# A change to a kernel

A Trainium2 kernel in Tile. Each change is traced through the code before it is run; then its result is given, and at the end why.

## The inputs

From the reference program:

~~~python
D_MODEL = 2048
BATCH = 1
SEQ = 256
DEPTH = 2
N_A_LAYERS = DEPTH // 2
N_B_LAYERS = DEPTH - N_A_LAYERS
SSM_EXPAND = 2
D_INNER = SSM_EXPAND * D_MODEL
SSM_HEAD_DIM = 64
SSM_HEADS = D_INNER // SSM_HEAD_DIM
SSM_GROUPS = 8
SSM_HEADS_PER_GROUP = SSM_HEADS // SSM_GROUPS
SSM_STATE = 128
CONV_K = 4
SSD_CHUNK = 256
CONV_DIM = D_INNER + 2 * SSM_GROUPS * SSM_STATE
A_IN_DIM = D_INNER + CONV_DIM + SSM_HEADS
GNORM_GROUPS = SSM_GROUPS
ATT_HEADS = 16
ATT_HEAD_DIM = D_MODEL // ATT_HEADS
ATT_WIDTH = ATT_HEADS * ATT_HEAD_DIM
B_IN_DIM = 2 * ATT_WIDTH
KV_DIM = 2 * ATT_WIDTH
MOBA_BLOCK = 256
MOBA_TOPK = 3
Q_CHUNK = 32
ROPE_THETA = 10000.0
EPS = 1e-5
kernel_name = "yoco_mamba2_moba_hybrid"
_drawn_inputs = setup_inputs
def setup_inputs(seed: int = 0) -> dict:
    key = jax.random.key(seed)
    ks = jax.random.split(key, 20)
    f32 = jnp.float32
    def nrm(k, shape, scale):
        return jax.random.normal(k, shape, f32) * scale
    def gain(k, shape):
        return 1.0 + 0.01 * jax.random.normal(k, shape, f32)
    dt = jnp.exp(jax.random.uniform(ks[5], (N_A_LAYERS, SSM_HEADS), f32)
                 * (math.log(0.1) - math.log(0.001)) + math.log(0.001))
    dt_bias = dt + jnp.log(-jnp.expm1(-dt))
    return {
        "x": jax.random.normal(ks[0], (BATCH, SEQ, D_MODEL), f32),
        "a_norm_g": gain(ks[1], (N_A_LAYERS, D_MODEL)),
        "a_w_in": nrm(ks[2], (N_A_LAYERS, D_MODEL, A_IN_DIM), D_MODEL ** -0.5),
        "a_conv_w": nrm(ks[3], (N_A_LAYERS, CONV_K, CONV_DIM), CONV_K ** -0.5),
        "a_conv_b": nrm(ks[4], (N_A_LAYERS, CONV_DIM), 0.01),
        "a_dt_bias": dt_bias,
        "a_A_log": jnp.log(jax.random.uniform(ks[6], (N_A_LAYERS, SSM_HEADS), f32, 1.0, 16.0)),
        "a_D": 1.0 + 0.1 * jax.random.normal(ks[7], (N_A_LAYERS, SSM_HEADS), f32),
        "a_gnorm_g": gain(ks[8], (N_A_LAYERS, D_INNER)),
        "a_w_out": nrm(ks[9], (N_A_LAYERS, D_INNER, D_MODEL), D_INNER ** -0.5),
        "kv_norm_g": gain(ks[10], (D_MODEL,)),
        "w_kv": nrm(ks[11], (D_MODEL, KV_DIM), D_MODEL ** -0.5),
        "b_norm_g": gain(ks[12], (N_B_LAYERS, D_MODEL)),
        "b_w_in": nrm(ks[13], (N_B_LAYERS, D_MODEL, B_IN_DIM), D_MODEL ** -0.5),
        "b_w_out": nrm(ks[14], (N_B_LAYERS, ATT_WIDTH, D_MODEL), ATT_WIDTH ** -0.5),
        "final_norm_g": gain(ks[15], (D_MODEL,)),
    }
def setup_inputs(seed=0):
    import zlib
    import numpy as np
    out = dict(_drawn_inputs(seed))
    spreads = {}
    factors = {'a_norm_g': 5.022,
     'a_conv_b': 5.757,
     'a_gnorm_g': 7.993,
     'kv_norm_g': 8.0,
     'b_norm_g': 8.0,
     'final_norm_g': 166.176,
     'a_D': 12.813}
    for name, (base, spread) in spreads.items():
        noise = np.random.default_rng([zlib.crc32(name.encode()), seed]).standard_normal(out[name].shape)
        drawn = base * np.exp(spread * noise) if base else spread * noise
        out[name] = __import__('jax').numpy.asarray(drawn.astype(out[name].dtype))
    for name, factor in factors.items():
        out[name] = (out[name] * factor).astype(out[name].dtype)
    return out
~~~

## The kernel

This version passes the check below. Parts that the changes do not touch are left out, as marked.

~~~python
import math
from contextlib import ExitStack
import concourse.bass as bass
import concourse.tile as tile
from concourse import mybir
from concourse._compat import with_exitstack
from concourse.masks import make_identity
F32 = mybir.dt.float32
F32R = mybir.dt.float32r
I32 = mybir.dt.int32
AF = mybir.ActivationFunctionType
OP = mybir.AluOpType
P = 128
L = 256
D = 2048
DI = 4096
CONV = 6144
NIN = 10304
G = 8
NH = 16
NEG = -1.0e30
EPS = 1e-5
RAW_BUFS = 4
HI_BUFS = 5
LOOK = 3
MAIN_BANKS = 4
LAG = 1500.0
MARGIN = 750.0
MARGIN_PE = 3000.0
ORDER = "B0 d0 C0 x0 z0 x1 z1 z3 x2 B1 z2 x3 o0 o1 C1 x4 o2 z4 x5 z5 o3 x6 z6 o10 x7 o11 o12 o21 z7 o23 o13 o22 o20 p0 p1 p2 p3".split()
LOAD = 4700.0
WRITE = 5000.0
READ = 7000.0
CALM = 7000.0
STREAM = "z7"
LULL = 1500.0
CROSS = 180.0
class Slots:
    def __init__(self, pool, sizes, banks=None):
        self.pool, self.banks, self.held = pool, banks, {}
        self.shape = {t: shape for t, (shape, _) in sizes.items()}
        self.idle = {t: list(range(n)) for t, (_, n) in sizes.items()}
    def free(self, tag):
        return len(self.idle[tag])
    def make(self, tag, i):
        return self.pool.tile(self.shape[tag], F32, name=tag, tag=f"{tag}{i}", bufs=1)
    def take(self, tag):
        assert self.idle[tag], tag
        i = self.idle[tag].pop(0)
        t = self.make(tag, i)
        self.held[t.tensor.name, t.offset] = tag, i
        if self.banks is not None:
            self.banks.add(t.tensor.name)
        return t
    def give(self, key):
        tag, i = self.held.pop(key)
        self.idle[tag].append(i)
class Parts(Slots):
    def __init__(self, pool, tag, place, shape, n):
        super().__init__(pool, {tag: (shape, n)})
        self.place, self.n, self.tile = place, n, None
    def make(self, tag, i):
        if self.tile is None:
            rows, *cols = self.shape[tag]
            self.tile = self.pool.tile([rows, self.n, *cols], F32, name=tag, tag=self.place)
        return self.tile[:, i]
class Clock:
    def __init__(self):
        self.writes, self.reads, self.last, self.banks = {}, {}, 0.0, set()
    def part(self, a):
        if a.tensor.name in self.banks:
            return a.tensor.name, 0, 0
        row = a.ap[0][0]
        first = a.offset % row if row else a.offset
        return a.tensor.name, first, first + sum(step * (n - 1) for step, n in a.ap[1:])
    def after(self, log, part, engine):
        name, lo, hi = part
        return max([end + (engine.latency if by is engine else CROSS) for x, y, end, by in log.get(name, ())
                    if x <= hi and y >= lo], default=0.0)
    def put(self, log, part, end, engine):
        name, lo, hi = part
        log[name] = [e for e in log.get(name, ()) if e[0] < lo or e[1] > hi][-7:] + [(lo, hi, end, engine)]
class Paced:
    def __init__(self, clock, engine, cost, latency):
        self.clock, self.engine, self.cost, self.latency, self.ns = clock, engine, cost, latency, 0.0
    def __getattr__(self, name):
        call = getattr(self.engine, name)
        def run(out, *args, **kw):
            c = self.clock
            ins = [c.part(a) for a in (*args, *kw.values()) if isinstance(a, bass.AP)]
            to = c.part(out)
            start = max([self.ns, c.after(c.writes, to, self), c.after(c.reads, to, self)]
                        + [c.after(c.writes, i, self) for i in ins])
            self.ns = c.last = start + self.cost(name, out, args, kw)
            c.put(c.writes, to, self.ns, self)
            for i in ins:
                c.put(c.reads, i, self.ns, self)
            return call(out, *args, **kw)
        return run
class Side:
    def __init__(self, clock, engines):
        self.gens, self.clock, self.engines = [], clock, engines
    def add(self, gen, ready=None):
        self.gens.append([gen, ready, self.clock.last])
    def advance(self, entry):
        gen, ready, _ = entry
        if ready is not None and not ready():
            return 0
        before = [e.ns for e in self.engines]
        at = 0.0
        try:
            entry[1] = next(gen)
            if isinstance(entry[1], float):
                at, entry[1] = entry[1], None
        except StopIteration:
            self.gens.remove(entry)
        entry[2] = max([entry[2], at] + [e.ns for e, b in zip(self.engines, before) if e.ns > b])
        return 1
    def some(self, most):
        PE = self.engines[0]
        for entry in list(self.gens):
            if most <= 0 or any(e.ns > PE.ns + LAG for e in self.engines):
                return
            if entry[2] <= PE.ns - (MARGIN_PE if getattr(entry[1], "pe", False) else MARGIN):
                most -= self.advance(entry)
    def step(self):
        return sum([self.advance(entry) for entry in list(self.gens)])
@with_exitstack
def trunk_kernel(ctx: ExitStack, tc: tile.TileContext, x, params, heads, a_w_in, a_w_dt, a_w_out, w_kv, b_w_in,
                 b_w_out, final_norm_g, rope_cs, out):
    nc = tc.nc
    clock = Clock()
    def is_ap(v):
        return isinstance(v, bass.AP)
    def pe_cost(name, out, args, kw):
        n = math.prod(out.shape[1:])
        if name == "transpose":
            return n / 1.2
        if kw["rhs"].dtype == F32R:
            return n / 2.4 + 13.5
        return 4 * n / 2.4 * (0.56 if out.shape[0] == 64 else 1.02)
    def act_cost(name, out, args, kw):
        fixed = 50.0 if args[0].tensor.name in clock.banks else 93.0
        return math.prod(out.shape[1:]) / 1.2 + fixed + 94.0 * sum(
            is_ap(kw.get(k)) for k in ("scale", "bias", "accum_out"))
    def dve_cost(name, out, args, kw):
        n = max(math.prod(a.shape[1:]) for a in (out, *filter(is_ap, args)))
        scalars = {"tensor_scalar": args[1:3], "scalar_tensor_tensor": args[1:2]}.get(name, ())
        return n / 0.96 + 69.0 + 60.0 * sum(map(is_ap, scalars))
    PE = Paced(clock, nc.tensor, pe_cost, 0.0)
    ACT = Paced(clock, nc.scalar, act_cost, 143.0)
    DVE = Paced(clock, nc.vector, dve_cost, 127.0)
    POOL, SP = nc.gpsimd, nc.sync
    def dram(t, offset, ap):
        return bass.AP(tensor=t.tensor, offset=t.offset + offset, ap=ap)
    const = ctx.enter_context(tc.tile_pool(name="const", bufs=1))
    big = ctx.enter_context(tc.tile_pool(name="big", bufs=1))
    wts = ctx.enter_context(tc.tile_pool(name="wts", bufs=RAW_BUFS))
    hbm = ctx.enter_context(tc.tile_pool(name="hbm", bufs=1, space=bass.MemoryType.DRAM))
    psum = ctx.enter_context(tc.tile_pool(name="psum", bufs=1, space=bass.MemoryType.PSUM))
    scratch = ExitStack()
    work = scratch.enter_context(tc.tile_pool(name="ssd", bufs=2, reuse_waits="tile"))
    S = [Slots(work, {"T": ([P, 512], 2), "u": ([P, 4, L], 1), "xs": ([P, 4, L], 4), "xd": ([P, 2, 512], 1),
                      "cb": ([P, 384], 4), "em": ([P, 2, 384], 4), "z": ([P, 1024], 1)})]
    banks = Slots(psum, {"s": ([P, 512], 8 - MAIN_BANKS)}, clock.banks)
    spare = Parts(big, "U", "y5", [P, 1024], 2)
    B = {}
    ctx.enter_context(tc.manual_schedule())
    side = Side(clock, [PE, ACT, DVE])
    def of(tag):
        return next(s for s in (banks, S[0], spare) if tag in s.shape)
    def can(*tags):
        def ready():
            return all(of(t).free(t) >= tags.count(t) for t in tags)
        ready.pe = "s" in tags
        return ready
    def take(tag):
        return of(tag).take(tag)
    freed = []
    def give(*tiles):
        for t in tiles:
            key = t.tensor.name, t.offset
            freed.append((next(s for s in (banks, S[0], spare) if key in s.held), key, clock.last))
    def settle(until):
        for f in [f for f in freed if f[2] <= until]:
            f[0].give(f[1])
            freed.remove(f)
    def force(until):
        settle(math.inf)
        hurry[0] = True
        while not until():
            assert side.step(), "side work waits for itself"
            settle(math.inf)
        hurry[0] = False
    def some(most):
        settle(PE.ns - MARGIN)
        side.some(most)
    def copied(t, begin=0.0, issue=700.0):
        copies[0] = max(PE.ns, copies[0], begin) + issue
        clock.put(clock.writes, clock.part(t), copies[0] + READ, POOL)
        return copies[0] + READ
    hurry = [False]
    quiet = [0.0]
    def lull(more=0.0):
        return hurry[0] or PE.ns >= quiet[0] + more
    def begun_now(begin=0.0):
        quiet[0] = max(PE.ns, quiet[0], begin) + LULL
    def make_room(tag):
        force(can(tag))
    blocks = []
    def block(w, n, ks, operand, form, evac, key):
        blocks.append(dict(w=w, n=n, ks=ks, operand=operand, form=form, evac=evac, key=key))
    units = []
    def lay_out():
        for b in blocks:
            ks = b["ks"][::16 if b["form"] == "dt" else 2]
            if b["form"] == "rows":
                units.extend([(b, k, None) for k in ks[:3]] + [(b, k, j) for j in (0, 1) for k in ks[3:]])
            else:
                units.extend((b, k, None) for k in ks)
        def late(first, n, m):
            i = next(i for i, u in enumerate(units) if u[0] is first)
            p, q = units[i:i + n], units[i + n:i + 2 * n]
            units[i:i + 2 * n] = p[:n - m] + q[:n - m] + p[n - m:] + q[n - m:]
        late(blocks[n_out], 4, 2)
        late(blocks[n_fin], 8, 2)
    RAW, HI, LO = {}, {}, {}
    loads, copies, ended = [0.0], [0.0], {}
    def load(u):
        if u >= len(units) or units[u][2] == 1:
            return
        b, k, _ = units[u]
        if b["form"] == "dt":
            t = wts.tile([P, 16, 64], F32, name="raw_dt", tag="raw")
            SP.dma_start(t.rearrange("p k c -> p (k c)"), b["w"])
        else:
            t = wts.tile([P, 2, 512], F32, name="raw", tag="raw")
            if u:
                SP.dma_start(t.rearrange("p i c -> p (i c)"), b["w"][b["n"], k // 2])
            else:
                for i in range(2):
                    SP.dma_start(t[:, i, :], b["w"][b["n"], 0][:, i * 512:(i + 1) * 512])
        RAW[u] = t
        loads[0] = max(loads[0] + 1200.0, DVE.ns)
        clock.put(clock.writes, clock.part(t), loads[0] + LOAD, SP)
    def split(u):
        b, k, j = units[u]
        if j == 1:
            HI[u], LO[u] = HI.pop(("kept", k)), LO.pop(("kept", k))
            return lambda: None
        t = RAW.pop(u)
        if b["form"] == "dt":
            HI[u] = big.tile([P, 16, P], F32R, name="dtp", tag="y6")
            hi, lo = HI[u][:, :, :64], HI[u][:, :, 64:]
        else:
            hi = wts.tile([P, 2, 512], F32R, name="hi", tag="hi", bufs=HI_BUFS)
            lo = wts.tile([P, 2, 512], F32R, name="lo", tag="lo", bufs=HI_BUFS)
            HI[u], LO[u] = hi, lo
        if j == 0:
            HI["kept", k], LO["kept", k] = hi, lo
        ACT.ns = max(ACT.ns, ended.get(u - HI_BUFS, 0.0))
        if not u:
            def part(i):
                ACT.activation(hi[:, i, :], t[:, i, :], AF.Copy)
                DVE.tensor_sub(lo[:, i, :], t[:, i, :], hi[:, i, :].bitcast(F32))
            return part
        ACT.activation(hi, t, AF.Copy)
        return lambda: DVE.tensor_sub(lo, t, hi.bitcast(F32))
    accs = {}
    def bank(name):
        t = psum.tile([P, 512], F32, name=name, tag="mm", bufs=MAIN_BANKS)
        clock.banks.add(t.tensor.name)
        return t
    def products(u):
        b, k, row = units[u]
        acc = accs.setdefault(id(b), {})
        if b["form"] == "dt":
            ps, w = bank("ps_dt"), HI.pop(u)
            for i in range(16):
                PE.matmul(ps, lhsT=w[:, i, :], rhs=b["operand"](i), start=i == 0, stop=i == 15)
            b["evac"](ps)
            some(4)
            return
        hi, lo, k0, k1 = HI.pop(u), LO.pop(u), b["ks"][0], b["ks"][-1]
        last = k + 1 == k1
        rows = (0, 1) if row is None else (row,)
        for j in rows:
            if k == k0:
                acc[j] = bank("ps")
            for i in range(2):
                xo = b["operand"](k + i)
                first, end = k + i == k0, k + i == k1
                xh, xl = xo[:, j * P:(j + 1) * P], xo[:, L + j * P:L + (j + 1) * P]
                PE.matmul(acc[j], lhsT=xh, rhs=hi[:, i, :], start=first, stop=False)
                PE.matmul(acc[j], lhsT=xl, rhs=hi[:, i, :], start=False, stop=False)
                PE.matmul(acc[j], lhsT=xh, rhs=lo[:, i, :], start=False, stop=end)
                if not end:
                    some(2)
            if last:
                b["evac"](acc[j], j)
            if u < 8:
                next(prep, None)
            some(2)
    turned = [0]
    def turn(ps, t, rows=None):
        if rows is not None:
            ACT.activation(ps, ps, AF.Copy, scale=rows[:, t:t + 1])
        if t == 0:
            make_room("U")
            st["U"] = take("U")
            turned[0] += 1
            st["D"] = hbm.tile([L, 512], F32, name="turned", tag=f"D{turned[0] % 2}")
        make_room("T")
        T, U, D = take("T"), st["U"], st["D"]
        DVE.transpose(T.rearrange("p (q j l) -> p q j l", q=4, j=4), ps.rearrange("p (j q l) -> p q j l", q=4, j=4))
        SP.dma_start(D[t * P:(t + 1) * P, :], T)
        written = DVE.ns + WRITE
        freed.append((S[0], (T.tensor.name, T.offset), written))
        if t:
            for q in range(4):
                src = bass.AP(tensor=D.tensor, offset=D.offset + q * P, ap=[[512, 32], [32 * 512, 8], [1, P]])
                POOL.dma_start(U[32 * q:32 * q + 32].rearrange("p (b c) -> p b c", b=8), src)
            begun_now(written)
            return U, copied(U, written, 4 * 600.0)
        return U, None
    def by_channel(U):
        return U.rearrange("p (b j l) -> p j b l", b=8, j=4)
    def in_32s(a):
        return a.rearrange("p j (b l) -> p j b l", l=32)
    g_a = const.tile([P, 16], F32, name="g_a")
    SP.dma_start(g_a, params[:, :16])
    xl = [big.tile([P, D], F32, name=f"xl{t}", tag=f"y{4 + t}") for t in range(2)]
    xv = x[0].rearrange("(t p) d -> p t d", p=P)
    def load_x(h):
        for t in range(2):
            SP.dma_start(xl[t][:, h * 512:(h + 1) * 512], xv[:, t, h * 512:(h + 1) * 512])
    load_x(0)
    ident = const.tile([P, P], F32, name="ident")
    make_identity(nc, ident)
    par = const.tile([P, 336], F32, name="par")
    POOL.dma_start(par, params[:, 16:])
    dta = const.tile([64, 2], F32, name="dta")
    POOL.dma_start(dta, heads)
    tri = const.tile([P, 384], F32, name="tri", tag="c0")
    POOL.memset(tri, 1.0)
    for c in (0, 256):
        POOL.affine_select(out=tri[:, c:c + P], in_=tri[:, c:c + P], compare_op=OP.is_ge, fill=0.0, base=0,
                           pattern=[[1, P]], channel_multiplier=-1)
    def rsqrt(t, count):
        v, h, y, a = (t[:, i, :] for i in range(4))
        DVE.tensor_scalar(v, v, 1.0 / count, EPS, op0=OP.mult, op1=OP.add)
        if DVE.ns > PE.ns:
            yield
        DVE.tensor_scalar(y.bitcast(I32), v.bitcast(I32), 1, None, op0=OP.logical_shift_right)
        DVE.tensor_scalar(h, v, -0.5, None, op0=OP.mult)
# ... lines 356 to 370 left out
    def root(t, count):
        v, h, y, a = (t[:, i, :] for i in range(4))
        DVE.tensor_scalar(v, v, 1.0 / count, EPS, op0=OP.mult, op1=OP.add)
        ACT.activation(h, v, AF.Sqrt)
        DVE.reciprocal(y, h)
        DVE.tensor_mul(a, y, y)
        DVE.tensor_mul(a, a, v)
        DVE.tensor_scalar(a, a, -0.5, 1.5, op0=OP.mult, op1=OP.add)
        DVE.tensor_mul(y, y, a)
    ones = const.tile([P, 2], F32, name="ones")
    DVE.memset(ones[:, 0:1], 1.0)
    ACT.activation(ones[:, 1:2], ones[:, 0:1], AF.Sqrt)
    ss = const.tile([P, 2, 4], F32, name="ss")
    early = big.tile([P, 2, 1024], F32, name="early", tag="y6")
    DVE.memset(early[:, 0, 512:512 + P], 1.0)
    warm = take("s")
    def warm_up():
        w = early[:, 0, 512:512 + P]
        PE.matmul(warm.rearrange("p (a c) -> p a c", a=4), lhsT=w, rhs=w[:, None, :].to_broadcast([P, 4, P]),
                  start=True, stop=True)
    warm_up()
    warm_up()
    nt = const.tile([P, 4, 2], F32, name="r0")
    r0 = nt[:, 2, :]
    r0h = const.tile([P, 2], F32, name="r0h")
    def squares(h):
        ACT.activation(early[:, 0, :512], xl[0][:, h * 512:(h + 1) * 512], AF.Square, accum_out=ss[:, 0, h:h + 1])
        v = xl[1][:, h * 512:(h + 1) * 512]
        DVE.scalar_tensor_tensor(early[:, 1, :512], v, 1.0, v, op0=OP.mult, op1=OP.mult, accum_out=ss[:, 1, h:h + 1])
    def first_norm():
        DVE.tensor_reduce(nt[:, 0, :], ss, axis=mybir.AxisListType.X, op=OP.add)
        root(nt, D)
        DVE.tensor_scalar(r0h, r0, 0.5, None, op0=OP.mult)
    cbias, cw = par[:, 0:48], par[:, 112:304]
    g_gn, g_kv, g_b, Dv = par[:, 48:80], par[:, 80:96], par[:, 96:112], par[:, 304:336]
    negA = const.tile([64, 1], F32, name="negA")
    def parameters():
        DVE.tensor_scalar(cw, cw, 0.5, None, op0=OP.mult)
        DVE.tensor_scalar(cbias, cbias, 0.5, None, op0=OP.mult)
        ACT.activation(negA, dta[:, 1:2], AF.Exp)
        DVE.tensor_scalar(negA, negA, -1.0, None, op0=OP.mult)
    def operand(dst, v, gain):
        ACT.activation(dst[:, :L], v, AF.Copy, scale=gain)
        DVE.scalar_tensor_tensor(dst[:, L:], v, gain, dst[:, :L].bitcast(F32), op0=OP.mult, op1=OP.subtract)
    def operands(dst, v, n=L):
        ACT.activation(dst[:, :, :n], v, AF.Copy)
        DVE.tensor_sub(dst[:, :, n:], v, dst[:, :, :n].bitcast(F32))
    hT = big.tile([P, 16, 2 * L], F32R, name="hT", tag="op")
    yn = {}
    st = {}
    when = {}
    def h_gen():
        for k in range(16):
            p = take("s")[:, :L]
            for t in range(2):
                PE.transpose(p[:, t * P:(t + 1) * P], xl[t][:, k * P:(k + 1) * P], ident)
            operand(hT[:, k, :], p, g_a[:, k:k + 1])
            st["h", k] = True
            banks.give((p.tensor.name, p.offset))
            yield
    def dt_evac(ps):
        w = big.tile([P, 5, L], F32, name="dtw", tag="y7")
        v, t, t2 = (w[0:64, i, :] for i in range(3))
        ACT.activation(t, ps[0:64, L:], AF.Copy)
        DVE.tensor_copy(t2, ps[64:128, :L])
        DVE.tensor_add(v, ps[0:64, :L], t)
        DVE.tensor_add(v, v, t2)
        make_room("s")
        p = take("s")[:, :L]
        for i in range(2):
            PE.transpose(p[:, i * P:(i + 1) * P], r0[:, i:i + 1].to_broadcast([P, P]), ident)
        DVE.tensor_mul(v, v, p[0:64])
        give(p)
        DVE.tensor_scalar(v, v, dta[:, 0:1], None, op0=OP.add)
        side.add(dt_gen(w))
    def dt_gen(w):
# ... lines 447 to 451 left out
        DVE.tensor_scalar(m, e, 2.0, None, op0=OP.add)
# ... lines 453 to 461 left out
        DVE.scalar_tensor_tensor(m, m, 1.0, s, op0=OP.add, op1=OP.mult)
        DVE.tensor_scalar(e, u, 0.0, None, op0=OP.max)
        dt = s2
        DVE.scalar_tensor_tensor(dt, m, 2.0, e, op0=OP.mult, op1=OP.add)
        yield
        a, b = m, e
        DVE.tensor_scalar(b, dt, negA, None, op0=OP.mult)
        POOL.memset(u, 1.0)
        yield
        DVE.tensor_tensor_scan(a, u, b, 0.0, OP.mult, OP.add)
        yield
        AC = hbm.tile([64, L], F32, name="AC")
        POOL.dma_start(AC, a)
        st["AC"] = AC
        b = w[:, 2, :]
        DVE.tensor_copy(b[64:128, :], a)
        DVE.tensor_copy(b[0:64, :], dt)
        yield DVE.ns + 3000.0
        yield can("s")
        p = take("s")[:, :L].rearrange("p (t c) -> p t c", t=2)
        for t in range(2):
            PE.transpose(p[:, t, :], b[:, t * P:(t + 1) * P], ident)
        yield
        dal = const.tile([P, 2, P], F32, name="dal", tag="c1")
# ... lines 486 to 488 left out
    def conv_gen(U, there, c, key, group=None):
# ... lines 490 to 507 left out
        DVE.scalar_tensor_tensor(v, u, 1.0, v, op0=OP.add, op1=OP.mult)
        st[key], when[key] = v, clock.last
        if group is None:
            give(u)
            return
        yield
        U = u.rearrange("p j l -> p (j l)")
# ... lines 515 to 517 left out
        X = hbm.tile([P, 1024], F32, name="turned_x", tag=f"X{group % 2}")
        SP.dma_start(X, U)
        written = DVE.ns + WRITE
        for b in range(4):
            src = bass.AP(tensor=X.tensor, offset=X.offset + b * L, ap=[[1024, 32], [32 * 1024, 4], [1, L]])
            POOL.dma_start(U[32 * b:32 * b + 32].rearrange("p (a c) -> p a c", a=4), src)
        yield copied(U, written, 4 * 600.0)
        yield lambda: "dal" in st and can("xd")()
        xd = take("xd")
        for t in range(2):
# ... lines 528 to 531 left out
        give(u)
        st["xd", group], when["xd", group] = xd, clock.last
    def conv_evac(c, key, group=None):
        def evac(ps, t):
            U, there = turn(ps, t, r0)
            if t:
                side.add(conv_gen(U, there, c, key, group))
        return evac
    def cb_gen(q):
        B, C = st.pop(("B", q)), st.pop(("C", q))
# ... lines 542 to 552 left out
    def c_evac(q):
        base = conv_evac(40 + 4 * q, ("C", q))
        def evac(ps, t):
            base(ps, t)
            if t:
                side.add(cb_gen(q), lambda: ("B", q) in st and ("C", q) in st)
        return evac
    def em_gen(g, j):
        c = 4 * g + j
        E = take("em")
        AC = st["AC"]
        R = bass.AP(tensor=AC.tensor, offset=AC.offset + 2 * c * L, ap=[[0, P], [L, 2], [1, L]])
        POOL.dma_start(E[:, :, :L], R)
        begun_now()
        yield copied(E)
# ... lines 568 to 575 left out
        DVE.tensor_mul(E, E, st["cb", g][:, None, :].to_broadcast([P, 2, 384]))
        st["em", g, j], when["em", g, j] = E, clock.last
        st["ems", g] = st.get(("ems", g), 0) + 1
        if st["ems", g] == 4:
            give(st["cb", g])
    def y_gen(g):
# ... lines 582 to 585 left out
        Q = []
        for i in (0, 2):
            q = take("s").rearrange("p (j l) -> p j l", j=2)
            Q.append(q)
            for j in (i, i + 1):
                E = st.pop(("em", g, j))
# ... lines 592 to 616 left out
    def norm_gen(g):
# ... lines 618 to 622 left out
        s = big.tile([P, 4, L], F32, name="squares", tag=f"y{g % 5}")
# ... lines 624 to 632 left out
        v = const.tile([P, 4, 2], F32, name=f"nt{g % 2}")
# ... lines 634 to 639 left out
        R = take("s")[:, :L]
# ... lines 641 to 647 left out
        yn[g] = big.tile([P, 4, 2 * L], F32R, name=f"yn{g}", tag=f"y{g % 5}")
# ... lines 649 to 653 left out
    def z_gen(U, there, g):
        yield there
        if g in (1, 3):
            yield lambda: g == 1 or st.get(("n", 1)) == 4
            z = big.tile([P, 1024], F32, name=f"z{g}", tag="y4")
# ... lines 659 to 663 left out
        DVE.scalar_tensor_tensor(z, z, 1.0, U, op0=OP.add, op1=OP.mult)
        give(U)
        st["z", g] = z
    def z_evac(g):
        def evac(ps, t):
            U, there = turn(ps, t, r0h)
            if t:
                side.add(z_gen(U, there, g))
        return evac
    def x_evac(g):
        base = conv_evac(4 * g, ("xs", g), g)
        def evac(ps, t):
            base(ps, t)
            if not t:
                return
            for j in range(4):
                side.add(em_gen(g, j), lambda: "AC" in st and can("em")() and lull())
            side.add(y_gen(g))
            side.add(norm_gen(g), lambda: st.get(("n", g)) == 4)
        return evac
    def h_op(k):
        return hT[:, k, :]
    def open_b():
        force(lambda: not side.gens)
        scratch.close()
        p = scratch.enter_context(tc.tile_pool(name="att", bufs=2, reuse_waits="tile"))
# ... lines 690 to 692 left out
        B["x1T"] = [p.tile([P, 8, L], F32, name=f"x1T{i}", tag=f"V{i}", bufs=1) for i in range(2)]
        cs = p.tile([P, 2, L], F32, name="cs", bufs=1)
        POOL.dma_start(cs, rope_cs)
        B["cs"] = cs
        negm = const.tile([P, L], F32, name="negm", tag="c1")
        POOL.memset(negm, 0.0)
        POOL.affine_select(out=negm[:, P:], in_=negm[:, P:], compare_op=OP.is_ge, fill=NEG, base=0,
                           pattern=[[-1, P]], channel_multiplier=1)
        B["negm"] = negm
    def x1_load(t):
        for n in range(4):
            yield lambda: lull(LULL) and ("o", n) in st and can("T")()
            x1, w, c = B["x1"][t], take("T"), slice(n * 512, (n + 1) * 512)
            POOL.dma_start(w, xv[:, t, c])
            begun_now()
            yield copied(w)
            DVE.tensor_add(x1[:, c], x1[:, c], w)
            give(w)
            st["x1", t] = n
# ... lines 712 to 731 left out
    def out_evac(n, first, last):
        def evac(ps, t):
            if "x1" not in B:
                B["x1"] = [big.tile([P, D], F32, name=f"x1{i}", tag=f"y{7 - i}") for i in range(2)]
# ... lines 736 to 746 left out
            if n == 0:
                B["kvop"] = big.tile([P, 16, 2 * L], F32R, name="kvop", tag="op")
            side.add(x1_gen(n))
            if n == 3:
                side.add(r1_gen())
                B["K"] = [big.tile([P, 8, L], F32, name=f"K{i}", tag=f"y{4 + i}") for i in range(2)]
        return evac
    def r1_gen():
        yield lambda: all(("squares", n, t) in st for n in range(4) for t in range(2))
        p = B["p"]
        r1 = p.tile([P, 4, 2], F32, name="r1", bufs=1)
# ... lines 758 to 761 left out
        r1h = p.tile([P, 2], F32, name="r1h", bufs=1)
        DVE.tensor_scalar(r1h, r1, 0.5, None, op0=OP.mult)
        B["r1h"] = r1h
        yield can("s")
        R = take("s")[:, :L]
# ... lines 767 to 769 left out
        rB = const.tile([P, L], F32, name="rB", tag="c0")
# ... lines 771 to 773 left out
        csr = p.tile([P, 2, L], F32, name="csr", bufs=1)
        DVE.tensor_mul(csr, B["cs"], rB[:, None, :].to_broadcast([P, 2, L]))
        B["csr"] = csr
        bop = [big.tile([P, 4, 2 * L], F32R, name=f"bop{i}", tag=f"y{i}") for i in range(4)]
# ... lines 778 to 786 left out
        B["V"] = [p.tile([P, 2, 1024], F32, name=f"V{i}", tag=f"V{i}", bufs=1) for i in range(2)]
# ... lines 788 to 795 left out
        elif kind in "BCxz":
# ... lines 797 to 805 left out
    def rope(dst, u, cs):
        tmp = take("T")
        t, dst = in_32s(tmp.rearrange("p (h l) -> p h l", h=2)), in_32s(dst)
        cos, sin = (in_32s(cs[:, i:i + 1, :]).to_broadcast([P, 2, 8, 32]) for i in range(2))
        DVE.tensor_mul(t[0:64], u[64:128], sin[64:128])
        DVE.tensor_mul(t[64:128], u[0:64], sin[0:64])
        DVE.tensor_mul(dst, u, cos)
        DVE.tensor_add(dst, dst, t)
        give(tmp)
    class Half:
        def __init__(self, U, i, left):
            self.U, self.heads, self.left = U, by_channel(U)[:, 2 * i:2 * i + 2], left
        def read(self):
            self.left[0] -= 1
            if not self.left[0]:
                give(self.U)
    def two(U):
        left = [2]
        return [Half(U, i, left) for i in range(2)]
    def k_evac(n):
        def gen(half, there, h):
            yield there
            yield can("T")
            rope(B["K"][h // 8][:, h % 8:h % 8 + 2, :], half.heads, B["csr"])
            half.read()
            st["k", h] = True
        def evac(ps, t):
            U, there = turn(ps, t)
            if t:
                for i, half in enumerate(two(U)):
                    side.add(gen(half, there, 4 * n + 2 * i), lambda: "csr" in B)
        return evac
    def v_evac(n):
        def evac(ps, t):
            if "V" not in B:
                force(lambda: "V" in B)
            ACT.activation(B["V"][n // 2][:, t, n % 2 * 512:(n % 2 + 1) * 512], ps, AF.Copy,
                           scale=B["r1h"][:, t:t + 1])
            if n == 3 and t:
                B["oop"] = big.tile([P, 16, 2 * L], F32R, name="oop", tag="op")
        return evac
    scale = float(P) ** -0.5
    def att_gen(half, there, h0):
# ... lines 849 to 873 left out
        for e in range(2):
            for i, c in enumerate((slice(0, 128), slice(128, 384))):
                a = 2 * e + i
                ACT.activation(E[:, e, c], E[:, e, c], AF.Exp, bias=m[:, 4 + a:5 + a], scale=scale,
                               accum_out=m[:, 8 + a:9 + a])
        yield
        DVE.reciprocal(m[:, 12:16], m[:, 8:12])
# ... lines 881 to 885 left out
        W = take("PT")
        DVE.transpose(W.rearrange("p e l -> p (e l)").rearrange("p (b k l) -> p k b l", b=4, k=6),
                      E.rearrange("p e (k b l) -> p (e k) b l", k=3, b=4))
        X = hbm.tile([P, 768], F32, name="turned_E", tag=f"E{h0 // 2 % 2}")
        SP.dma_start(X, W.rearrange("p e l -> p (e l)"))
        written = DVE.ns + WRITE
        freed.append((S[0], (W.tensor.name, W.offset), written))
        for b in range(4):
            src = bass.AP(tensor=X.tensor, offset=X.offset + b * 192, ap=[[768, 32], [32 * 768, 4], [1, 192]])
            POOL.dma_start(E[32 * b:32 * b + 32].rearrange("p e l -> p (e l)").rearrange("p (a c) -> p a c", a=4), src)
        yield copied(E, written, 4 * 600.0)
        Wk = E.rearrange("p e l -> p (e l)").rearrange("p (a e k l) -> p e k a l", a=4, e=2, k=3)
# ... lines 898 to 906 left out
        yield
        if ("gate", h0) not in st:
            yield can("q")
            z = take("q")
# ... lines 911 to 914 left out
        gate = st.pop(("gate", h0))
        DVE.tensor_mul(gate.heads, in_32s(o), gate.heads)
        give(o)
        yield
        operands(in_32s(B["oop"][:, h0:h0 + 2, :]), gate.heads, 8)
        gate.read()
        st["op", h0] = st["op", h0 + 1] = True
    def q_evac(n):
        def evac(ps, t):
            U, there = turn(ps, t)
            if t:
                for i, half in enumerate(two(U)):
                    side.add(att_gen(half, there, 4 * n + 2 * i))
        return evac
    def gate_gen(U, there, n):
        yield there
        for c in (slice(0, 512), slice(512, 1024)):
            yield can("T")
            th = take("T")
            ACT.activation(th, U[:, c], AF.Tanh, scale=0.5)
            yield
            DVE.scalar_tensor_tensor(U[:, c], th, 1.0, U[:, c], op0=OP.add, op1=OP.mult)
            give(th)
        for i, half in enumerate(two(U)):
            st["gate", 4 * n + 2 * i] = half
    def zb_evac(n):
        def evac(ps, t):
            U, there = turn(ps, t)
            if t:
                side.add(gate_gen(U, there, n))
        return evac
    def b_op(k):
        return B["bop"][k // 4][:, k % 4, :]
    for n in range(4):
        block(w_kv, n, range(16), lambda k: B["kvop"][:, k, :], "x", k_evac(n), "kv")
    for n in range(4):
        block(w_kv, 4 + n, range(16), lambda k: B["kvop"][:, k, :], "x", v_evac(n), "kv")
    for kind, n in ("z0", "q0", "q1", "q2", "z1", "q3", "z2", "z3"):
        n = int(n)
        if kind == "q":
            block(b_w_in, n, range(16), b_op, "x", q_evac(n), "b")
        else:
            block(b_w_in, 4 + n, range(16), b_op, "x", zb_evac(n), "b")
    def fin_add(n, t, ps):
        v = B["x1"][t][:, n * 512:(n + 1) * 512]
        DVE.tensor_add(v, ps, v)
        make_room("T")
        s = take("T")
        ACT.activation(s, v, AF.Square, accum_out=ss[:, t, n:n + 1])
        give(s)
        return v
    def fin_evac(n):
        def evac(ps, t):
            if n == 1 and t == 0:
                ACT.activation(ones[:, 1:2], ones[:, 0:1], AF.Sqrt)
            if n == 0 and t == 0:
                B["gf"] = big.tile([P, D], F32, name="gf", tag="y0")
                POOL.dma_start(B["gf"], dram(final_norm_g, 0, [[0, P], [1, D]]))
            v = fin_add(n, t, ps)
            DVE.tensor_mul(v, v, B["gf"][:, n * 512:(n + 1) * 512])
        return evac
    def fin_part():
        p = B["p"].tile([P, 2], F32, name="part", bufs=1)
        DVE.tensor_reduce(p, ss[:, :, 0:3], axis=mybir.AxisListType.X, op=OP.add)
        DVE.tensor_scalar(p, p, 1.0 / D, EPS, op0=OP.mult, op1=OP.add)
        B["part"] = p
    def last_evac(ps, t):
# ... lines 982 to 988 left out
        sq, w = take("T"), B["p"].tile([P, 7], F32, name="sfin", bufs=2)
        s, s2, b, m, h, y, a = (w[:, i:i + 1] for i in range(7))
        ACT.activation(sq[:, :256], v, AF.Square, accum_out=s)
        DVE.scalar_tensor_tensor(sq[:, 256:], v2, 1.0, v2, op0=OP.mult, op1=OP.mult, accum_out=s2)
        give(sq)
        DVE.scalar_tensor_tensor(b, s2, 1.0 / D, B["part"][:, t:t + 1], op0=OP.mult, op1=OP.add)
# ... lines 995 to 998 left out
        DVE.scalar_tensor_tensor(a, y, h, y, op0=OP.mult, op1=OP.mult)
        DVE.scalar_tensor_tensor(y, a, 1.5, y, op0=OP.add, op1=OP.mult)
        for engine, c, e in ((DVE, 0, 256), (ACT, 256, 1024), (DVE, 1024, 1536), (None, 1536, 2048)):
            if engine is ACT:
                ACT.activation(o[:, c:e], o[:, c:e], AF.Copy, scale=y)
            elif engine is DVE:
                DVE.tensor_scalar(o[:, c:e], o[:, c:e], y, None, op0=OP.mult)
            else:
                DVE.scalar_tensor_tensor(o[:, c:e], o[:, c:e], y, gf[:, c:e], op0=OP.mult, op1=OP.mult)
            SP.dma_start(dram(out, t * P * D + c, [[D, P], [1, e - c]]), o[:, c:e])
    n_fin = len(blocks)
    for n in range(4):
        block(b_w_out, n, range(16), lambda k: B["oop"][:, k, :], "rows" if n == 3 else "x",
              last_evac if n == 3 else fin_evac(n), "op")
    names = {id(blocks[i]): name for i, name in names.items()}
    lay_out()
    first_p = next(i for i, u in enumerate(units) if u[0] is blocks[n_out])
    prep = h_gen()
    for h in range(1, 3):
        load(2 * h - 2)
        load(2 * h - 1)
        load_x(h)
    part = split(0)
    for i in range(2):
        next(prep)
        if not i:
            warm_up()
        part(i)
    next(prep)
    banks.give((warm.tensor.name, warm.offset))
    load(4)
    begun = 1
    for u in range(len(units)):
        while begun <= min(u + (1 if u < 7 else u - 5 if u < 7 + LOOK else LOOK), len(units) - 1):
            split(begun)()
            load(begun + RAW_BUFS)
            if begun == 1:
                load_x(3)
            begun += 1
        if u in (1, 3, 5, 6):
            squares(u // 2)
        if u == 7:
            first_norm()
        if u == 7:
            parameters()
        b, k, _ = units[u]
        need = b["key"], k + (15 if b["form"] == "dt" else 1)
        if need not in st:
            force(lambda: need in st)
        if u == first_p + 4:
            open_b()
        products(u)
        ended[u] = PE.ns
        if k + 2 > b["ks"][-1]:
            st["done", names.get(id(b))] = True
    scratch.close()
_OUTS = [((1, 256, 2048), 'float32')]
def _rope_table():
    import numpy as _np
    f = _np.float32
    inv = f(10000.0) ** (-_np.arange(0, 128, 2, dtype=f) / f(128))
    ang = _np.arange(256, dtype=f)[:, None] * inv[None, :]
    cos, sin = _np.cos(ang).T, _np.sin(ang).T
    return _np.ascontiguousarray(_np.stack([_np.concatenate([cos, cos]), _np.concatenate([sin, -sin])], axis=1),
                                 dtype=f)
def _laid_out(inputs):
    import numpy as _np
    def tiles(w):
        k, n = w.shape
        return w.reshape(k // 256, 2, 128, n // 512, 512).transpose(3, 0, 2, 1, 4).reshape(n // 512, k // 256, 128, 1024)
    def channels(v):
        return v.reshape(-1, 128).T
    i = {n: _np.asarray(a) for n, a in inputs.items()}
    w = i["a_w_in"][0]
    first = w.shape[1] - 64
    dt = w[:, first:].reshape(16, 128, 64).transpose(1, 0, 2).reshape(128, 1024)
    conv = _np.concatenate([channels(i["a_conv_w"][0][t]) for t in range(4)], axis=1)
    d = _np.repeat(i["a_D"][0].reshape(32, 2), 64, axis=1).T
    params = _np.concatenate([channels(i["a_norm_g"]), channels(i["a_conv_b"]), channels(i["a_gnorm_g"]),
                              channels(i["kv_norm_g"]), channels(i["b_norm_g"]), conv, d], axis=1)
    heads = _np.stack([i["a_dt_bias"][0], i["a_A_log"][0]], axis=1)
    return [("x", i["x"]), ("params", params), ("heads", heads), ("a_w_in", tiles(w[:, :first])), ("a_w_dt", dt),
            ("a_w_out", tiles(i["a_w_out"][0])), ("w_kv", tiles(i["w_kv"])), ("b_w_in", tiles(i["b_w_in"][0])),
            ("b_w_out", tiles(i["b_w_out"][0])), ("final_norm_g", i["final_norm_g"]), ("rope_cs", _rope_table())]
def kernel(**inputs):
    import numpy as _np
    import concourse.bacc as _bacc
    import concourse.tile as _tile
    from concourse import mybir as _mybir
    from concourse.bass_utils import run_bass_kernel_spmd as _run
    nc = _bacc.Bacc("TRN2", target_bir_lowering=False, num_devices=1)
    arrays, args = {}, []
    named = [(n, _np.ascontiguousarray(a)) for n, a in _laid_out(inputs)]
    for name, a in named:
        arrays[f"in_{name}_dram"] = a
        args.append(nc.dram_tensor(f"in_{name}_dram", a.shape, _mybir.dt.from_np(a.dtype), kind="ExternalInput").ap())
    for i, (shape, dtype) in enumerate(_OUTS):
        dt = _mybir.dt.from_np(_np.dtype(dtype))
        args.append(nc.dram_tensor(f"out_{i}_dram", shape, dt, kind="ExternalOutput").ap())
    with _tile.TileContext(nc) as tc:
        trunk_kernel(tc, *args)
    r = _run(nc, [arrays], core_ids=[0])
    got = tuple(r.results[0][f"out_{i}_dram"] for i in range(len(_OUTS)))
    return got[0]
~~~

## The check

Each version is built for the chip and then run in the instruction-level simulator with its race detector on. The run must end, and the outputs must be finite and agree with the reference within bounds. A version can fail by a data race, a semaphore race, a deadlock, NaN or inf, wrong values, a read of memory that it has not written, or a refusal by the build. The simulator fills memory that was never written with NaN and refuses most reads of bytes that still belong to an earlier tile. Tile gives a tile its slot at its first write; tiles of one tag take their slots in the order in which the code first writes them, while other ready work may be reordered; a deadlock over slots is found when the kernel is built.

## Change 1, to the kernel above

~~~diff
--- before.py
+++ after.py
@@ -126,7 +126,7 @@
     def step(self):
         return sum([self.advance(entry) for entry in list(self.gens)])
 @with_exitstack
-def trunk_kernel(ctx: ExitStack, tc: tile.TileContext, x, params, heads, a_w_in, a_w_dt, a_w_out, w_kv, b_w_in,
+def trunk_kernel(ctx: ExitStack, tc: tile.TileContext, x, xT, params, heads, a_w_in, a_w_dt, a_w_out, w_kv, b_w_in,
                  b_w_out, final_norm_g, rope_cs, out):
     nc = tc.nc
     clock = Clock()
@@ -226,7 +226,7 @@
         late(blocks[n_fin], 8, 2)
     RAW, HI, LO = {}, {}, {}
     loads, copies, ended = [0.0], [0.0], {}
-    def load(u):
+    def load(u, half=None):
         if u >= len(units) or units[u][2] == 1:
             return
         b, k, _ = units[u]
@@ -234,12 +234,11 @@
             t = wts.tile([P, 16, 64], F32, name="raw_dt", tag="raw")
             SP.dma_start(t.rearrange("p k c -> p (k c)"), b["w"])
         else:
-            t = wts.tile([P, 2, 512], F32, name="raw", tag="raw")
-            if u:
+            t = RAW[0] if half else wts.tile([P, 2, 512], F32, name="raw", tag="raw")
+            if half is None:
                 SP.dma_start(t.rearrange("p i c -> p (i c)"), b["w"][b["n"], k // 2])
             else:
-                for i in range(2):
-                    SP.dma_start(t[:, i, :], b["w"][b["n"], 0][:, i * 512:(i + 1) * 512])
+                SP.dma_start(t[:, half, :], b["w"][b["n"], 0][:, half * 512:(half + 1) * 512])
         RAW[u] = t
         loads[0] = max(loads[0] + 1200.0, DVE.ns)
         clock.put(clock.writes, clock.part(t), loads[0] + LOAD, SP)
@@ -266,7 +265,7 @@
             return part
         ACT.activation(hi, t, AF.Copy)
         return lambda: DVE.tensor_sub(lo, t, hi.bitcast(F32))
-    accs = {}
+    accs, held = {}, []
     def bank(name):
         t = psum.tile([P, 512], F32, name=name, tag="mm", bufs=MAIN_BANKS)
         clock.banks.add(t.tensor.name)
@@ -296,7 +295,9 @@
                 PE.matmul(acc[j], lhsT=xh, rhs=lo[:, i, :], start=False, stop=end)
                 if not end:
                     some(2)
-            if last:
+            if last and u == 7:
+                held.append((acc[j], j))
+            elif last:
                 b["evac"](acc[j], j)
             if u < 8:
                 next(prep, None)
@@ -328,19 +329,16 @@
     def in_32s(a):
         return a.rearrange("p j (b l) -> p j b l", l=32)
     g_a = const.tile([P, 16], F32, name="g_a")
-    SP.dma_start(g_a, params[:, :16])
-    xl = [big.tile([P, D], F32, name=f"xl{t}", tag=f"y{4 + t}") for t in range(2)]
+    nc.scalar.dma_start(g_a, params[:, :16])
+    xt = [big.tile([P, 8, L], F32, name=f"xt{t}", tag=f"y{4 + t}") for t in range(2)]
     xv = x[0].rearrange("(t p) d -> p t d", p=P)
-    def load_x(h):
-        for t in range(2):
-            SP.dma_start(xl[t][:, h * 512:(h + 1) * 512], xv[:, t, h * 512:(h + 1) * 512])
-    load_x(0)
+    def load_x(k, n):
+        SP.dma_start(xt[k // 8][:, k % 8:k % 8 + n, :], xT[:, k:k + n, :])
+    load_x(0, 1)
     ident = const.tile([P, P], F32, name="ident")
     make_identity(nc, ident)
     par = const.tile([P, 336], F32, name="par")
-    POOL.dma_start(par, params[:, 16:])
     dta = const.tile([64, 2], F32, name="dta")
-    POOL.dma_start(dta, heads)
     tri = const.tile([P, 384], F32, name="tri", tag="c0")
     POOL.memset(tri, 1.0)
     for c in (0, 256):
@@ -394,11 +392,19 @@
     r0 = nt[:, 2, :]
     r0h = const.tile([P, 2], F32, name="r0h")
     def squares(h):
-        ACT.activation(early[:, 0, :512], xl[0][:, h * 512:(h + 1) * 512], AF.Square, accum_out=ss[:, 0, h:h + 1])
-        v = xl[1][:, h * 512:(h + 1) * 512]
-        DVE.scalar_tensor_tensor(early[:, 1, :512], v, 1.0, v, op0=OP.mult, op1=OP.mult, accum_out=ss[:, 1, h:h + 1])
+        total, s = early[:, 0, :512], early[:, 1, h % 2 * 512:(h % 2 + 1) * 512]
+        v = xt[h // 4][:, h % 4 * 2:h % 4 * 2 + 2, :].rearrange("p k l -> p (k l)")
+        ACT.activation(s if h else total, v, AF.Square)
+        if h:
+            DVE.tensor_add(total, total, s)
     def first_norm():
-        DVE.tensor_reduce(nt[:, 0, :], ss, axis=mybir.AxisListType.X, op=OP.add)
+        p = take("s")
+        for t in range(2):
+            for i in range(2):
+                PE.matmul(p[:, t:t + 1], lhsT=early[:, 0, i * L + t * P:i * L + (t + 1) * P], rhs=ones[:, 0:1],
+                          start=i == 0, stop=i == 1)
+        DVE.tensor_copy(nt[:, 0, :], p[:, 0:2])
+        give(p)
         root(nt, D)
         DVE.tensor_scalar(r0h, r0, 0.5, None, op0=OP.mult)
     cbias, cw = par[:, 0:48], par[:, 112:304]
@@ -421,12 +427,8 @@
     when = {}
     def h_gen():
         for k in range(16):
-            p = take("s")[:, :L]
-            for t in range(2):
-                PE.transpose(p[:, t * P:(t + 1) * P], xl[t][:, k * P:(k + 1) * P], ident)
-            operand(hT[:, k, :], p, g_a[:, k:k + 1])
+            operand(hT[:, k, :], xt[k // 8][:, k % 8, :], g_a[:, k:k + 1])
             st["h", k] = True
-            banks.give((p.tensor.name, p.offset))
             yield
     def dt_evac(ps):
         w = big.tile([P, 5, L], F32, name="dtw", tag="y7")
@@ -1014,31 +1016,35 @@
     lay_out()
     first_p = next(i for i, u in enumerate(units) if u[0] is blocks[n_out])
     prep = h_gen()
-    for h in range(1, 3):
-        load(2 * h - 2)
-        load(2 * h - 1)
-        load_x(h)
+    load(0, 0)
+    load_x(1, 1)
+    load(0, 1)
+    for h in range(1, 4):
+        load_x(2 * h, 2)
+        load(h)
     part = split(0)
     for i in range(2):
         next(prep)
-        if not i:
-            warm_up()
         part(i)
-    next(prep)
     banks.give((warm.tensor.name, warm.offset))
+    load_x(8, 2)
     load(4)
+    POOL.dma_start(par, params[:, 16:])
+    POOL.dma_start(dta, heads)
     begun = 1
     for u in range(len(units)):
         while begun <= min(u + (1 if u < 7 else u - 5 if u < 7 + LOOK else LOOK), len(units) - 1):
             split(begun)()
             load(begun + RAW_BUFS)
-            if begun == 1:
-                load_x(3)
+            if begun < 4:
+                load_x(8 + 2 * begun, 2)
             begun += 1
-        if u in (1, 3, 5, 6):
-            squares(u // 2)
-        if u == 7:
+        if 1 <= u <= 8:
+            squares(u - 1)
+        if u == 8:
             first_norm()
+            for ps, j in held:
+                blocks[0]["evac"](ps, j)
         if u == 7:
             parameters()
         b, k, _ = units[u]
@@ -1077,7 +1083,8 @@
     params = _np.concatenate([channels(i["a_norm_g"]), channels(i["a_conv_b"]), channels(i["a_gnorm_g"]),
                               channels(i["kv_norm_g"]), channels(i["b_norm_g"]), conv, d], axis=1)
     heads = _np.stack([i["a_dt_bias"][0], i["a_A_log"][0]], axis=1)
-    return [("x", i["x"]), ("params", params), ("heads", heads), ("a_w_in", tiles(w[:, :first])), ("a_w_dt", dt),
+    xt = i["x"][0].T.reshape(16, 128, 256).transpose(1, 0, 2)
+    return [("x", i["x"]), ("xT", xt), ("params", params), ("heads", heads), ("a_w_in", tiles(w[:, :first])), ("a_w_dt", dt),
             ("a_w_out", tiles(i["a_w_out"][0])), ("w_kv", tiles(i["w_kv"])), ("b_w_in", tiles(i["b_w_in"][0])),
             ("b_w_out", tiles(i["b_w_out"][0])), ("final_norm_g", i["final_norm_g"]), ("rope_cs", _rope_table())]
 def kernel(**inputs):
~~~

### Trace

1. The hunks, in the diff's order.
- The signature and `_laid_out` gain `xT`, of shape [128, 16, 256].
- `load(u, half)` fills unit 0's raw tile in two calls (tag `raw`, 4 slots).
- `held` keeps the two accumulators of unit 7 (tag `mm`, 4 banks).
- `g_a` moves to the scalar queue. `xt[0..1]` take tags `y4` and `y5` in place of `xl`. `load_x(k, n)` loads k-slices. `par` and `dta` load later.
- `squares(h)` sums element squares into `early` (tag `y6`). `first_norm` reduces them with four matmuls into an `s` bank.
- `h_gen` reads `xt` directly and uses no PSUM.
- The start order, the unit loop's `load_x`, the `squares` calls (u = 1..8) and `first_norm` (u = 8) change.

2. Does the host layout match? `x[0].T` is [2048, 256]. Reshaped to [16, 128, 256] and transposed it is [128, 16, 256], so partition p of slice k holds channel 128k+p. The old transposes gave the same. `args` is positional, and `xT` follows `x` in both lists.

3. Is unit 0's raw tile right? `load(0, 0)` has `half` = 0, which is falsy, so `wts.tile` makes a new tile and half 0 is loaded. `load(0, 1)` takes `RAW[0]` and loads columns 512:1024 into `t[:, 1, :]`. Then loads 1, 2 and 3 fill the four slots. `load(4)` comes after unit 0's reads through `part(0)` and `part(1)`, so the ring order holds.

4. Is every `xt` slice loaded before it is read?
- The calls are (0,1), (1,1), (2,2), (4,2), (6,2), (8,2), and then begun = 1, 2, 3 gives (10,2), (12,2), (14,2). That is 16 slices.
- `prep` runs k = 0, 1 before the loop and two steps per unit: u = 0 makes k = 2, 3; u = 3 makes 8, 9; u = 6 makes 14, 15.
- begun = 3 happens at u = 2, so slices 14 and 15 are loaded well before u = 6. At u = 7 `next(prep, None)` returns None.
- `squares(7)` at u = 8 reads slices 14 and 15 of `xt[1]`. All are written by then.

5. Are the new operands legal? `operand` now reads SBUF on ACT and DVE, with every operand starting at partition 0. `first_norm` uses fp32 lhsT [128, 128] and rhs [128, 1], output [128, 1] in one bank. Column 0 finishes its two-matmul group before column 1 starts with `start`. That second `start` clears bits only, not data, as the Trainium skill states in "PSUM — Partial Sum Buffer". Column 0 keeps its sum.

6. Do `par`, `dta` and `ones` arrive before use? `parameters()` runs at u = 7, after both POOL DMAs are issued, and Tile orders that read. `ones[:, 0:1]` is memset early.

7. Does the tag `y5` survive? `spare` makes its `U` tile on `y5`, first reached through `turn` with t == 0. The last read of `xt[1]` is `squares(7)` at u = 8. The evacuations of B0 are held, and run at u = 8 after `squares(7)` and `first_norm`. So `y5` is requested after its old tile's last access, and `r0` is written before `turn` scales by it. This is the ordering that `held` serves.

8. Banks: unit 7 leaves two `mm` banks unread, and the held evacuations run before `products(8)` takes its bank. `warm` is given back before the loop, so `first_norm` finds an `s` bank; its two columns are copied out before `give(p)`.

9. The tag `y6` needs the same question: who takes it after `early`? `split` holds, for a unit of form "dt", `HI[u] = big.tile([P, 16, P], F32R, name="dtp", tag="y6")`. The pool `big` has `bufs=1`, so `dtp` and `early` share one slot. When is this split run?
- ORDER starts "B0 d0". B0 has 16 k-slices in steps of 2, so units 0..7. d0 steps by 16, so it is unit 8. `late` moves only units of later blocks. The block definitions are partly left out, but the change's own use of u == 7 with `blocks[0]["evac"]` agrees with this count.
- The loop bound is `u + (1 if u < 7 else u - 5 if u < 7 + LOOK else LOOK)`. At u = 0 it is 1. At u = 3 it is 4. At u = 6 it is 7. At u = 7 it is 7 + 2 = 9.
- So at u = 7 the `while` runs `split(8)` and then `split(9)`, before the `squares` line of the same trip.

10. The order of accesses around that point, by hand:
- u = 6: `squares(5)` writes `early[:, 1, 512:1024]` on ACT and adds on DVE.
- u = 7: `split(8)` calls `ACT.activation(hi, t, AF.Copy)` into `dtp`, its first write, and the DVE subtraction into `lo`.
- u = 7, later: `squares(6)` writes `early[:, 1, 0:512]` on ACT, and DVE adds into `early[:, 0, :512]`.
- u = 8: `squares(7)` does the same, and `first_norm` reads `early[:, 0, ...]` on PE.
Before the change the last `squares` was at u = 6 and `first_norm` read `ss`, in pool `const`. So `early` had no access after `split(8)`; now it has several.

11. What does that do? `dtp` may take the `y6` slot only once `early` is released, and the release depends on every accessor of `early`, including `squares(6)`, `squares(7)` and the PE matmuls. The code is under `tc.manual_schedule()`, so ACT keeps the written order: the activation into `dtp` stands ahead of the activations of `squares(6)` and `squares(7)`. The first waits for the slot, and the accesses that would free it stand behind it on the same engine. DVE has the same shape, with the subtraction into `dtp` ahead of the additions. No second slot exists to break the cycle.

12. Could the cycle vanish through timing? `begun` and `u` are plain Python counters, and no modelled clock enters the bound, so it is met on every build. Could it show instead as stale data? The slot is not handed over while `early` has accessors pending, so the wait comes before any overwrite.

13. Weighing: layout, loads, `y5`, banks and the reduction close. The one fault is `early` on `y6`, used at u = 7 and u = 8 after `dtp` asks for that slot at u = 7. The forecast is a deadlock over a slot, found while the kernel is built, ahead of any value being computed.

Verdict before the run: it deadlocks (chance of passing: 4 in 100).

### Result

The version deadlocked.

~~~text
DeadlockException: Deadlock detected!
Tile dtp_301 (needed by I-302, InstActivation from kernel.py::98) is waiting for a slot of tag 'y6' of pool 'big' (bufs=1); all of that tag's slots are held by early_94.
Tile raw_304 (needed by I-305, InstDMACopy from kernel.py::239) is waiting for a slot of tag 'raw' (without tag= or offset=, a tile's tag is its name) of pool 'wts' (bufs=4); all of that tag's slots are held by raw_233, raw_257, raw_281, raw_dt_209.
If the tiles on a line above must be live at the same time, raise bufs= for their tag or give some of them another tag.
  line 1105, in kernel: with _tile.TileContext(nc) as tc:
~~~

## Trying a fix

Steps 9 to 11 found it: dtp_301, needed by I-302, waits for `y6`, held by early_94. The wait of raw_304 follows, because raw_dt_209 is still unread. A repair needs another slot for `early`; printed `y7` is first requested by `dtw`, inside `products(8)`, after `first_norm`.

~~~diff
--- before.py
+++ after.py
@@ -380,5 +380,5 @@
     ACT.activation(ones[:, 1:2], ones[:, 0:1], AF.Sqrt)
     ss = const.tile([P, 2, 4], F32, name="ss")
-    early = big.tile([P, 2, 1024], F32, name="early", tag="y6")
+    early = big.tile([P, 2, 1024], F32, name="early", tag="y7")
     DVE.memset(early[:, 0, 512:512 + P], 1.0)
     warm = take("s")
~~~

`dtp` becomes the first printed user of `y6`, so `split(8)` waits for nothing there. `dtw` takes `y7` only after every access of `early` is written. Both `early` and `x10` hold 2048 words per partition, so the tag does not grow. What remains is a left-out early user of `y7`, which is unlikely, or a second fault behind the deadlock; the loads, banks and sums recount cleanly. Chance of passing: 88 in 100.

The patched version passed the check.

The run confirms that moving `early` to `y7` clears both waits and that the check finds no second fault behind them; it was not run on a chip. The patch cures the fault and gives up no part of the change. `dtw` now waits for the uses of `early`, but the PE products that it reads already follow `first_norm` on that engine. No run tested the change's other hunks alone.

## Why change 1 failed

A tag with one slot passes to its next tile only when all accesses of the tile that holds it are done. Where engines keep the written order, that next tile's first write must not stand ahead of such an access on the same engine, or ahead of work that such an access waits for. The slot count comes from the message and the pool's `bufs=1`. Before the change, `first_norm` read `ss` from `const`, and the last `squares` at u = 6 came before `split(8)`.

On a chip. The build stops while the instructions are being ordered, so no program exists and nothing reaches a chip.

The trace in hindsight. The cause was reached. Steps 9 to 11 decided it, and they hold when recounted: the bounds 1, 4, 7 and 9, and the place of `split(8)` ahead of `squares(6)` at u = 7. Step 10 is loose where it says that `squares(7)` "does the same": for h = 7 the scratch half is 512:1024, which does not alter the cycle. Step 9 relied on block definitions that are partly left out; the message confirms the tile and tag. The trace did not follow the `raw` ring to the second waiting tile. The patched version keeps the layout, loads, `y5` use, banks and reduction unchanged, which settles for the check the places the trace closed.

To carry over. When a change makes a scratch tile live later, list every tile that shares its tag and compare the new last access with the first write of the tile that takes its slot next. Include the writes that a look-ahead loop issues earlier in the same trip.
